# Moving the low-part weight split of the first two second-FFN units of each layer from the Vector engine to GpSimd

A Trainium2 kernel in raw Bass, reviewed for correctness before it was run.

## The reference

~~~python
import math
import jax, jax.numpy as jnp
from jax import lax
import numpy as np
D_MODEL = 1024
BATCH = 1
SEQ = 256
DEPTH = 2
DEC_BATCH = 8
DEC_SEQ = 1
PAST_LEN = 2048
PAGE_SIZE = 128
POOL_WIDTH = D_MODEL // 2
LRU_WIDTH = D_MODEL - POOL_WIDTH
MIX_WIDTH = POOL_WIDTH + LRU_WIDTH
IN_WIDTH = POOL_WIDTH + 2 * LRU_WIDTH
POOL_WINDOWS = (2, 4, 8, 16)
N_POOL_GROUPS = len(POOL_WINDOWS)
POOL_GROUP_DIM = POOL_WIDTH // N_POOL_GROUPS
POOL_BUF = max(POOL_WINDOWS) - 1
N_LRU_HEADS = 8
LRU_HEAD_DIM = LRU_WIDTH // N_LRU_HEADS
CONV_WIDTH = 4
LRU_C = 8.0
D_FF = 128 * int(round(8 * D_MODEL / 3 / 128))
N_MOD = 9
ALPHA = (2 * DEPTH) ** 0.25
BETA = (8 * DEPTH) ** -0.25
LN_EPS = 1e-5
kernel_name = "hybrid_pool_rglru_macaron_deepnorm_step"
def layer_norm(x, g, b):
    xf = x.astype(jnp.float32)
    mu = jnp.mean(xf, -1, keepdims=True)
    var = jnp.mean(jnp.square(xf - mu), -1, keepdims=True)
    y = (xf - mu) * lax.rsqrt(var + LN_EPS)
    return (y * g.astype(jnp.float32) + b.astype(jnp.float32)).astype(x.dtype)
def modulate(x, shift, scale):
    return x * (1.0 + scale[:, None, :]) + shift[:, None, :]
def swiglu(h, w_gu, w_down):
    gu = jnp.einsum('bld,df->blf', h, w_gu)
    g, u = jnp.split(gu, 2, axis=-1)
    return jnp.einsum('blf,fd->bld', jax.nn.silu(g) * u, w_down)
def pool_mixer(u, buf, pos0, w_pool, pool_scale):
    B, L, _ = u.shape
    z = jnp.concatenate([buf.astype(u.dtype), u], axis=1)
    cs = jnp.cumsum(z.astype(jnp.float32), axis=1)
    cs = jnp.pad(cs, ((0, 0), (1, 0), (0, 0)))
    end = cs[:, POOL_BUF + 1:]
    pos = pos0 + jnp.arange(L)
    means = []
    for g, w in enumerate(POOL_WINDOWS):
        sl = slice(g * POOL_GROUP_DIM, (g + 1) * POOL_GROUP_DIM)
        start = cs[:, POOL_BUF + 1 - w: POOL_BUF + 1 - w + L, sl]
        cnt = jnp.minimum(pos + 1, w).astype(jnp.float32)[None, :, None]
        means.append((end[..., sl] - start) / cnt)
    pooled = jnp.concatenate(means, axis=-1).astype(u.dtype) - u
    pooled = pooled.reshape(B, L, N_POOL_GROUPS, POOL_GROUP_DIM)
    y = jnp.einsum('blgc,gcd->blgd', pooled, w_pool).reshape(B, L, POOL_WIDTH)
    return y * pool_scale, z[:, -POOL_BUF:]
def causal_conv(v, buf, conv_w, conv_b):
    L = v.shape[1]
    z = jnp.concatenate([buf.astype(v.dtype), v], axis=1)
    y = conv_b + sum(z[:, k:k + L] * conv_w[k] for k in range(CONV_WIDTH))
    return y, z[:, -(CONV_WIDTH - 1):]
def rglru(xc, h0, w_a, b_a, w_x, b_x, lam):
    B, L, _ = xc.shape
    xh = xc.reshape(B, L, N_LRU_HEADS, LRU_HEAD_DIM)
    r = jax.nn.sigmoid(jnp.einsum('blhi,hij->blhj', xh, w_a).reshape(B, L, LRU_WIDTH) + b_a)
    i = jax.nn.sigmoid(jnp.einsum('blhi,hij->blhj', xh, w_x).reshape(B, L, LRU_WIDTH) + b_x)
    log_a = -LRU_C * r.astype(jnp.float32) * jax.nn.softplus(-lam.astype(jnp.float32))
    a = jnp.exp(log_a)
    mult = jnp.sqrt(-jnp.expm1(2.0 * log_a))
    bx = mult * (i * xc).astype(jnp.float32)
    def step(h, inp):
        a_t, b_t = inp
        h = a_t * h + b_t
        return h, h
    hT, hs = lax.scan(step, h0.astype(jnp.float32), (jnp.swapaxes(a, 0, 1), jnp.swapaxes(bx, 0, 1)))
    return jnp.swapaxes(hs, 0, 1).astype(xc.dtype), hT.astype(h0.dtype)
def layer(x, c, st_pool, st_conv, st_h, pos0,
          w_ada, b_ada, ffn1_wgu, ffn1_wdown, w_in, w_out, w_pool, pool_scale,
          conv_w, conv_b, w_rg_a, b_rg_a, w_rg_x, b_rg_x, lru_lambda,
          ffn2_wgu, ffn2_wdown, ln_g, ln_b):
    B = x.shape[0]
    mod = (jax.nn.silu(c) @ w_ada + b_ada).reshape(B, N_MOD, D_MODEL)
    s1, sc1, g1, s2, sc2, g2, s3, sc3, g3 = [mod[:, k] for k in range(N_MOD)]
    h = modulate(x, s1, sc1)
    x = layer_norm(ALPHA * x + 0.5 * (1.0 + g1)[:, None] * swiglu(h, ffn1_wgu, ffn1_wdown), ln_g[0], ln_b[0])
    h = modulate(x, s2, sc2)
    proj = jnp.einsum('bld,de->ble', h, w_in)
    u_pool = proj[..., :POOL_WIDTH]
    u_lru = proj[..., POOL_WIDTH:POOL_WIDTH + LRU_WIDTH]
    u_gate = proj[..., POOL_WIDTH + LRU_WIDTH:]
    y_pool, new_pool = pool_mixer(u_pool, st_pool, pos0, w_pool, pool_scale)
    xc, new_conv = causal_conv(u_lru, st_conv, conv_w, conv_b)
    y_lru, new_h = rglru(xc, st_h, w_rg_a, b_rg_a, w_rg_x, b_rg_x, lru_lambda)
    y_lru = y_lru * jax.nn.gelu(u_gate)
    mix = jnp.einsum('ble,ed->bld', jnp.concatenate([y_pool, y_lru], axis=-1), w_out)
    x = layer_norm(ALPHA * x + (1.0 + g2)[:, None] * mix, ln_g[1], ln_b[1])
    h = modulate(x, s3, sc3)
    x = layer_norm(ALPHA * x + 0.5 * (1.0 + g3)[:, None] * swiglu(h, ffn2_wgu, ffn2_wdown), ln_g[2], ln_b[2])
    return x, new_pool, new_conv, new_h
def setup_inputs(seed: int = 0) -> dict:
    key = jax.random.key(seed)
    ks = jax.random.split(key, 32)
    f32 = jnp.float32
    n = lambda k, s, sc: jax.random.normal(k, s, f32) * sc
    u = jax.random.uniform(ks[20], (DEPTH, LRU_WIDTH), f32, 0.9, 0.999)
    s = u ** (1.0 / LRU_C)
    lam = jnp.log(s) - jnp.log1p(-s)
    return {
        "x_prompt": n(ks[0], (BATCH, SEQ, D_MODEL), 1.0),
        "x_sample": n(ks[1], (DEC_BATCH, DEC_SEQ, D_MODEL), 1.0),
        "state_pool": n(ks[2], (DEPTH, DEC_BATCH, POOL_BUF, POOL_WIDTH), 1.0),
        "state_conv": n(ks[3], (DEPTH, DEC_BATCH, CONV_WIDTH - 1, LRU_WIDTH), 1.0),
        "state_rglru": n(ks[4], (DEPTH, DEC_BATCH, LRU_WIDTH), 0.5),
        "c_prompt": n(ks[5], (BATCH, D_MODEL), 1.0),
        "c_sample": n(ks[6], (DEC_BATCH, D_MODEL), 1.0),
        "w_ada": n(ks[7], (DEPTH, D_MODEL, N_MOD * D_MODEL), 0.1 * D_MODEL ** -0.5),
        "b_ada": n(ks[8], (DEPTH, N_MOD * D_MODEL), 0.01),
        "ffn1_wgu": n(ks[9], (DEPTH, D_MODEL, 2 * D_FF), D_MODEL ** -0.5),
        "ffn1_wdown": n(ks[10], (DEPTH, D_FF, D_MODEL), BETA * D_FF ** -0.5),
        "w_in": n(ks[11], (DEPTH, D_MODEL, IN_WIDTH), D_MODEL ** -0.5),
        "w_out": n(ks[12], (DEPTH, MIX_WIDTH, D_MODEL), BETA * MIX_WIDTH ** -0.5),
        "w_pool": n(ks[13], (DEPTH, N_POOL_GROUPS, POOL_GROUP_DIM, POOL_GROUP_DIM), POOL_GROUP_DIM ** -0.5),
        "pool_scale": 1.0 + n(ks[14], (DEPTH, POOL_WIDTH), 0.1),
        "conv_w": n(ks[15], (DEPTH, CONV_WIDTH, LRU_WIDTH), CONV_WIDTH ** -0.5),
        "conv_b": n(ks[16], (DEPTH, LRU_WIDTH), 0.01),
        "w_rg_a": n(ks[17], (DEPTH, N_LRU_HEADS, LRU_HEAD_DIM, LRU_HEAD_DIM), LRU_HEAD_DIM ** -0.5),
        "b_rg_a": n(ks[18], (DEPTH, LRU_WIDTH), 0.01),
        "w_rg_x": n(ks[19], (DEPTH, N_LRU_HEADS, LRU_HEAD_DIM, LRU_HEAD_DIM), LRU_HEAD_DIM ** -0.5),
        "b_rg_x": n(ks[21], (DEPTH, LRU_WIDTH), 0.01),
        "lru_lambda": lam,
        "ffn2_wgu": n(ks[22], (DEPTH, D_MODEL, 2 * D_FF), D_MODEL ** -0.5),
        "ffn2_wdown": n(ks[23], (DEPTH, D_FF, D_MODEL), BETA * D_FF ** -0.5),
        "ln_g": 1.0 + n(ks[24], (DEPTH, 3, D_MODEL), 0.02),
        "ln_b": n(ks[25], (DEPTH, 3, D_MODEL), 0.02),
    }
def reference(x_prompt, x_sample, state_pool, state_conv, state_rglru, c_prompt, c_sample,
              w_ada, b_ada, ffn1_wgu, ffn1_wdown, w_in, w_out, w_pool, pool_scale,
              conv_w, conv_b, w_rg_a, b_rg_a, w_rg_x, b_rg_x, lru_lambda,
              ffn2_wgu, ffn2_wdown, ln_g, ln_b):
    bp = x_prompt.shape[0]
    dt = x_prompt.dtype
    zero_pool = jnp.zeros((bp, POOL_BUF, POOL_WIDTH), dt)
    zero_conv = jnp.zeros((bp, CONV_WIDTH - 1, LRU_WIDTH), dt)
    zero_h = jnp.zeros((bp, LRU_WIDTH), dt)
    xp, xs = x_prompt, x_sample
    pool_p, conv_p, h_p, pool_s, conv_s, h_s = [], [], [], [], [], []
    for l in range(DEPTH):
        wl = (w_ada[l], b_ada[l], ffn1_wgu[l], ffn1_wdown[l], w_in[l], w_out[l], w_pool[l], pool_scale[l],
              conv_w[l], conv_b[l], w_rg_a[l], b_rg_a[l], w_rg_x[l], b_rg_x[l], lru_lambda[l],
              ffn2_wgu[l], ffn2_wdown[l], ln_g[l], ln_b[l])
        xp, npool, nconv, nh = layer(xp, c_prompt, zero_pool, zero_conv, zero_h, 0, *wl)
        pool_p.append(npool); conv_p.append(nconv); h_p.append(nh)
        xs, npool, nconv, nh = layer(xs, c_sample, state_pool[l], state_conv[l], state_rglru[l], PAST_LEN, *wl)
        pool_s.append(npool); conv_s.append(nconv); h_s.append(nh)
    return (xp, xs,
            jnp.stack(pool_p), jnp.stack(conv_p), jnp.stack(h_p),
            jnp.stack(pool_s), jnp.stack(conv_s), jnp.stack(h_s))
_drawn_inputs = setup_inputs
def setup_inputs(seed=0):
    import zlib
    import numpy as np
    out = dict(_drawn_inputs(seed))
    spreads = {}
    factors = {'b_rg_a': 26.194, 'b_rg_x': 8.0}
    for name, (base, spread) in spreads.items():
        noise = np.random.default_rng([zlib.crc32(name.encode()), seed]).standard_normal(out[name].shape)
        drawn = base * np.exp(spread * noise) if base else spread * noise
        out[name] = __import__('jax').numpy.asarray(drawn.astype(out[name].dtype))
    for name, factor in factors.items():
        out[name] = (out[name] * factor).astype(out[name].dtype)
    return out
~~~

## The kernel before

This version passed the check below.

Parts that the change does not touch are left out, as marked.

~~~python
from contextlib import ExitStack
import concourse.bass as bass
from concourse import mybir
from concourse.alu_op_type import AluOpType as ALU
ACT = mybir.ActivationFunctionType
F32 = mybir.dt.float32
F32R = mybir.dt.float32r
AX_X = mybir.AxisListType.X
P = 128
SLOTS = 3
ADA_SLOTS = 4
WINDOWS = (2, 4, 8, 16)
class Own:
    def __init__(self, eng, sem):
        self.eng, self.sem, self.n = eng, sem, 0
    def did(self, ins):
        ins.then_inc(self.sem, 1)
        self.n += 1
    def wait(self):
        self.eng.wait_ge(self.sem, self.n)
    def then(self, ins):
        self.did(ins)
        self.wait()
def trunk(nc: bass.Bass, x_prompt, x_sample, state_pool, state_conv, state_rglru, c_prompt, c_sample,
# ... lines 25 to 27 left out
    DEPTH, D, _ = w_in.shape
    TP = x_prompt.shape[1]
    B = x_sample.shape[0]
    T = TP + B
    DT = D // P
    FT = ffn1_wdown.shape[1] // P
    WT = pool_scale.shape[1] // P
    BUF = state_pool.shape[2]
    CW = conv_w.shape[1]
    NMOD = w_ada.shape[2] // D
    HD = w_rg_a.shape[2]
    C = 1 + B
    ALPHA = (2 * DEPTH) ** 0.25
    EPS = 1e-5 / ALPHA ** 2
    LRU_C = 8.0
    assert (DEPTH, TP, B, DT, FT, WT, CW, HD, BUF) == (2, 256, 8, 8, 21, 4, 4, 64, 15)
    UP_UNITS, DOWN_UNITS, IN_UNITS, OUT_UNITS = FT, 12, 6, 6
    UNITS = 2 * (UP_UNITS + DOWN_UNITS) + IN_UNITS + OUT_UNITS
    UP = (0, UP_UNITS + DOWN_UNITS + IN_UNITS + OUT_UNITS)
    DOWN = (UP[0] + UP_UNITS, UP[1] + UP_UNITS)
    IN = DOWN[0] + DOWN_UNITS
    OUT = IN + IN_UNITS
    ALL_UNITS = DEPTH * UNITS
    OUT_PLAN = [(0, 2, 0), (2, 3, 0), (5, 3, 0), (0, 2, 1), (2, 3, 1), (5, 3, 1)]
    def width(g):
        u = g % UNITS
        if OUT <= u < UP[1]:
            return 4 * OUT_PLAN[u - OUT][1] * P
        if DOWN[0] <= u < IN or u >= DOWN[1]:
# ... lines 57 to 59 left out
    CHUNKS = 4
    HALVES = 2
    VECTORS = DEPTH * NMOD
    AFTER = {2: 9, 3: 15, 4: 20, 5: 26, 9: 57, 10: 65, 12: 85, 13: 93, 14: 101}
    FIRST_HALF = {AFTER[a]: a for a in AFTER}
    LOAD_BEHIND = {2: (4, 4), 3: (15, 16), 4: (21, 22), 5: (26, 27), 6: (32, 33), 7: (38, 38), 8: (45, 46),
                   9: (50, 51), 10: (63, 64), 11: (71, 72), 12: (82, 83), 13: (91, 92), 14: (99, 100), 15: (107, 108),
                   16: (116, 116), 17: (123, 124)}
    BEHIND = {}
# ... lines 69 to 71 left out
    SLICE = 2 * P
    SLICES = D // SLICE
    N_BIAS = 3
    N_ROWS = 9
    N_HEADS = 5
    STATS = 3 * DEPTH
    MODS = 3 * DT + 2
    HIGHS = 3 * (DT + 1) + 2
    with ExitStack() as ctx:
        def sb(name, shape, dt=F32, c=ctx):
            return c.enter_context(nc.sbuf_tensor(name, shape, dt))
        def sem(name):
            return ctx.enter_context(nc.semaphore(name))
        raw = sb("raw", [P, SLOTS, 16 * P])
        w_hi = sb("w_hi", [P, SLOTS, 16 * P], F32R)
        w_lo = sb("w_lo", [P, SLOTS, 16 * P], F32R)
        ada_raw = sb("ada_raw", [P, ADA_SLOTS, 2 * D])
        x = sb("x", [P, DT, T])
# ... lines 90 to 151 left out
        bank = [ctx.enter_context(nc.psum_tensor(f"bank{i}", [P, 512], F32)) for i in range(8)]
        MEAN, VAR = 4, 5
        ROWS = 2
        GATES = ((0, 0, 4), (0, 1, 5), (1, 0, 0), (1, 1, 1), (0, 2, 2), (0, 3, 3), (1, 2, 0), (1, 3, 1))
# ... lines 156 to 165 left out
        PSC, CB, BA, BX, LAM = 0, 5, 6, 7, 8
# ... lines 167 to 169 left out
        param_landed = [sem(f"param_landed{l}") for l in range(DEPTH)]
        w_landed = [sem(f"w_landed{i}") for i in range(SLOTS)]
        ada_landed = [sem(f"ada_landed{i}") for i in range(ADA_SLOTS)]
        stored = sem("stored")
        rows_stored = sem("rows_stored")
        y_stored = sem("y_stored")
        consts = sem("consts")
        lo_split = sem("lo_split")
        units_done = sem("units_done")
        tile_done = sem("tile_done")
# ... lines 180 to 183 left out
        pick_ready = sem("pick_ready")
        hi_split = sem("hi_split")
        gate_done = sem("gate_done")
        h_hi_done = sem("h_hi_done")
# ... lines 188 to 249 left out
        ada_view = w_ada.rearrange("l (j k p) (v d) -> l v j p k d", j=CHUNKS, p=P, v=NMOD)
        def ready(eng, g):
            eng.wait_ge(lo_split, g + 1)
        block = ctx.enter_context(nc.Block())
        @block.sync
        def _(sync):
            def load_unit(g):
                l, u, slot = g // UNITS, g % UNITS, g % SLOTS
                if g >= SLOTS:
                    ready(sync, g - SLOTS)
                if u < DOWN[0] or UP[1] <= u < DOWN[1]:
                    f = int(u >= UP[1])
                    half = raw[:, slot].rearrange("p (h k c) -> p h k c", h=2, c=P)
                    for h in range(2):
                        sync.dma_start(half[:, h], gu_view[f][l, h, u - UP[f]]).then_inc(w_landed[slot], 16)
                elif u < IN or u >= DOWN[1]:
                    f = int(u >= DOWN[1])
                    pair, third = divmod(u - DOWN[f], 3)
                    dst = raw[:, slot].rearrange("p (k c) -> p k c", c=2 * P)
                    for a, b in ((0, 4), (4, 7)):
                        sync.dma_start(dst[:, a:b], down_view[f][l, third, pair, :, a:b])\
                            .then_inc(w_landed[slot], 16)
                elif u < OUT:
                    dst = raw[:, slot].rearrange("p (k c) -> p k c", c=2 * P)
                    for k in (0, 4):
                        sync.dma_start(dst[:, k:k + 4], in_view[l, u - IN, :, k:k + 4]).then_inc(w_landed[slot], 16)
                else:
                    m, n, kh = OUT_PLAN[u - OUT]
                    dst = raw[:, slot, 0:4 * n * P].rearrange("p (k c) -> p k c", c=n * P)
                    for k in (0, 2):
                        sync.dma_start(dst[:, k:k + 2],
# ... lines 281 to 311 left out
        def _(pool):
# ... lines 313 to 315 left out
            pool.memset(cT[:], 0.0).then_inc(consts, 1)
            pool.memset(eps[:], EPS).then_inc(consts, 1)
            pool.memset(wg[:], 0.0).then_inc(consts, 1)
            for g, w in enumerate(WINDOWS):
                pool.memset(inv_head[:, g, w - 1:16], 1.0 / w).then_inc(consts, 1)
                for t in range(w - 1):
                    pool.memset(inv_head[:, g, t:t + 1], 1.0 / (t + 1)).then_inc(consts, 1)
            n = 6 + WT + sum(w - 1 for w in WINDOWS)
            pool.wait_ge(consts, n)
            pool.affine_select(out=ident[:], in_=ident[:], compare_op=ALU.not_equal, fill=1.0, base=0,
                               pattern=[[-1, P]], channel_multiplier=1).then_inc(consts, 1)
            def load(l, dst, src):
                pool.dma_start(dst, src).then_inc(param_landed[l], 16)
            lw = lambda a, l: a[l].rearrange("(r c) -> r c", c=P)
            nb, nl = NMOD * DT, 3 * DT
            def load_bias(l):
                for dst, src in ((p_rows[l][0:nb, :], lw(b_ada, l)),
                                 (p_rows[l][nb:nb + nl, :], ln_g[l].rearrange("i (r c) -> (i r) c", c=P)),
                                 (p_rows[l][nb + nl:nb + 2 * nl, :], ln_b[l].rearrange("i (r c) -> (i r) c", c=P))):
                    pool.dma_start(dst, src).then_inc(bias_landed, 16)
            def load_rows(l):
                load(l, q_rows[l][0:WT, :], lw(pool_scale, l))
                load(l, q_rows[l][WT:5 * WT, :], conv_w[l].rearrange("k (r c) -> (k r) c", c=P))
                for i, a in ((5, conv_b), (6, b_rg_a), (7, b_rg_x), (8, lru_lambda)):
                    load(l, q_rows[l][i * WT:(i + 1) * WT, :], lw(a, l))
                load(l, st_rows[l][0:B * BUF, :], state_pool[l].rearrange("b t d -> (b t) d"))
                load(l, r_rows[l][0:B * (CW - 1), :], state_conv[l].rearrange("b t d -> (b t) d"))
                load(l, r_rows[l][24:24 + B, :], state_rglru[l])
            def load_heads(l):
                pool.dma_start(wp[:], w_pool[l].rearrange("g c d -> c g d")).then_inc(heads_landed, 16)
                for k, a in enumerate((w_rg_a, w_rg_x)):
                    for e in range(2):
                        heads = a[l].rearrange("(m e) i j -> e i m j", e=2)[e]
                        pool.dma_start(wg[HD * e:HD * (e + 1), k, :, HD * e:HD * (e + 1)], heads)\
                            .then_inc(heads_landed, 16)
            load_bias(0)
            ready(pool, 1)
            load_rows(0)
            load_bias(1)
            load_rows(1)
            ready(pool, 5)
            load_heads(0)
            for l in range(DEPTH):
                pool.dma_start(pool_sample[l, :, 0:BUF - 1], state_pool[l, :, 1:BUF]).then_inc(stored, 16)
                pool.dma_start(conv_sample[l, :, 0:CW - 2], state_conv[l, :, 1:CW - 1]).then_inc(stored, 16)
            def finish_x(l, i):
                n = l * 3 + i
                pool.wait_ge(rstd_ready, n + 1)
                ready(pool, l * UNITS + (IN, UP[1], UNITS)[i] + 2)
                for m in range(DT):
                    pool.wait_ge(less_mean, n * DT + m + 1)
                    pool.tensor_tensor(x[:, m], z[:, m], rstd[:], ALU.mult).then_inc(x_scaled, 1)
                    pool.wait_ge(x_scaled, n * DT + m + 1)
                    pool.tensor_scalar(x[:, m], x[:, m], ln_g_of(l, i)[:, m:m + 1], ln_b_of(l, i)[:, m:m + 1],
                                       ALU.mult, ALU.add).then_inc(x_ready, 1)
            for l in range(DEPTH):
                finish_x(l, 0)
                if l + 1 < DEPTH:
                    pool.wait_ge(gate_mm, 2 * WT)
                    pool.wait_ge(pool_mm, WT)
                    load_heads(l + 1)
                finish_x(l, 1)
                pool.wait_ge(rows_ready, l + 1)
                a = BUF + B
                for dst, lo, hi in ((pool_prompt[l, 0], 32 - a, 32 - B), (pool_sample[l, :, BUF - 1], 32 - B, 32),
                                    (conv_prompt[l, 0], 64 - B - (CW - 1), 64 - B),
                                    (conv_sample[l, :, CW - 2], 64 - B, 64),
                                    (h_prompt[l], 96 - B - 1, 96 - B), (h_sample[l], 96 - B, 96)):
                    pool.dma_start(dst, s_rows[lo:hi, :]).then_inc(rows_stored, 16)
                if l + 1 < DEPTH:
                    finish_x(l, 2)
            pool.wait_ge(stored, DEPTH * 2 * 16)
            pool.wait_ge(rows_stored, DEPTH * 6 * 16)
        N_CONSTS = 7 + WT + sum(w - 1 for w in WINDOWS)
        @block.tensor
        def _(pe):
            def transpose_rows(out, rows):
                return pe.transpose(out, rows, ident[0:rows.shape[0], 0:rows.shape[0]])
            pe.wait_ge(consts, N_CONSTS)
            pe.wait_ge(c_silu, 1)
            for m in range(DT):
                t = transpose_rows(bank[0][:, m * C:(m + 1) * C], c_rows[:, m * P:(m + 1) * P])
            t.then_inc(init_out, 1)
            pe.wait_ge(x_landed, 32)
            for m in range(DT):
                b = bank[1 + m % 4]
                if m >= 4:
                    if m % 2:
                        pe.wait_ge(init_read_act, (m - 3) // 2)
                    else:
                        pe.wait_ge(init_read, (m - 4) // 2 + 2)
                for a in range(TP // P):
                    transpose_rows(b[:, a * P:(a + 1) * P], x_rows[:, a, m * P:(m + 1) * P])
                transpose_rows(b[:, TP:T], xs_rows[:, m * P:(m + 1) * P]).then_inc(init_out, 1)
            pe.wait_ge(bias_landed, N_BIAS * 16)
            transpose_rows(bank[5][:, 0:120], p_rows[0][0:120, :]).then_inc(bias_out, 1)
            def product(out, hi, lo, r_hi, r_lo, start, stop, done=None):
                pe.matmul(out, hi, r_hi, start=start, stop=False)
                pe.matmul(out, hi, r_lo, start=False, stop=False)
                mm = pe.matmul(out, lo, r_hi, start=False, stop=stop)
                if stop and done is not None:
                    mm.then_inc(done, 1)
                return mm
            def weight(slot, i):
                return w_hi[:, slot, i * P:(i + 1) * P], w_lo[:, slot, i * P:(i + 1) * P]
            def stat(out, w, src, start, stop):
                return pe.matmul(out[:, 0:T], w[:], src, start=start, stop=stop)
            def vector_half(a, h):
                b = bank[6 + a % 2]
                if h == 0:
                    if a < 4:
                        pe.wait_ge(prep_read, 4)
                        pe.wait_ge(slice_read, 2 * SLICES)
                    else:
                        pe.wait_ge(mod_read, a - 3)
                for c in (2 * h, 2 * h + 1):
                    pe.wait_ge(ada_landed[c], (a + 1) * 16)
# ... lines 433 to 466 left out
            def products(l, f, k):
                g0 = l * UNITS + UP[f]
                pe.wait_ge(m_ready, l * MODS + f * (DT + 2 + DT) + k + 1)
                for j in range(2):
                    product(bank[2 * j][:, 0:T], *weight((g0 + j) % SLOTS, k), m_hi[:, k], m_lo[:, k],
                            k == 0, k == DT - 1, gate_done)
                    product(bank[2 * j + 1][:, 0:T], *weight((g0 + j) % SLOTS, DT + k), m_hi[:, k], m_lo[:, k],
                            k == 0, k == DT - 1, units_done)
            def slices(q):
# ... lines 476 to 492 left out
            def first_units():
                slices(0)
                pe.wait_ge(init_read, 1 + DT // 2)
                pe.wait_ge(init_read_act, DT // 2)
                ready(pe, 0)
                for q in range(1, SLICES):
                    slices(q)
                    if q == 1:
                        ready(pe, 1)
                    products(0, 0, 2 * q - 2)
                    products(0, 0, 2 * q - 1)
                products(0, 0, DT - 2)
                products(0, 0, DT - 1)
            def up_phase(l, f, vector):
                g0 = l * UNITS + UP[f]
                if l == 0 and f == 0:
                    first_units()
                else:
                    ready(pe, g0 + 1)
                    for k in range(DT):
                        products(l, f, k)
                if vector is not None:
                    vector_turn(vector)
                for n in range(2, UP_UNITS):
                    g, turn = g0 + n, (2 * l + f) * FT + n
                    b = 2 * (n % 3)
                    ready(pe, g)
                    if n >= 3:
                        pe.wait_ge(gate_read, turn - 2)
                    for k in range(DT):
                        product(bank[b][:, 0:T], *weight(g % SLOTS, k), m_hi[:, k], m_lo[:, k],
                                k == 0, k == DT - 1, gate_done)
                    if n >= 3:
                        pe.wait_ge(up_read, turn - 2)
                    for k in range(DT):
                        product(bank[b + 1][:, 0:T], *weight(g % SLOTS, DT + k), m_hi[:, k], m_lo[:, k],
                                k == 0, k == DT - 1, units_done)
                    if l == 0 and f == 0 and n in (5, 7):
# ... lines 531 to 538 left out
            def down_phase(l, f):
                n = l * 3 + 2 * f
                h0_turn = (2 * l + f) * FT
                for pair in range(4):
                    for third in range(3):
                        g = l * UNITS + DOWN[f] + 3 * pair + third
                        ready(pe, g)
                        pe.wait_ge(h_ready, h0_turn + 7 * (third + 1))
                        if third == 0:
# ... lines 548 to 551 left out
                        for i in range(2):
# ... lines 553 to 556 left out
                            for k in range(7):
                                mm = product(bank[2 * (pair % 2) + i][:, 0:T], *weight(g % SLOTS, 2 * k + i),
                                             h_hi[:, 7 * third + k], h_lo[:, 7 * third + k],
                                             third == 0 and k == 0, third == 2 and k == 6)
# ... lines 561 to 599 left out
            def mixer(l, vector):
                g0 = l * UNITS + IN
                ready(pe, g0)
                ready(pe, g0 + 1)
                for k in range(DT):
                    pe.wait_ge(m_ready, l * MODS + DT + k + 1)
                    for u in range(2):
                        for i in range(2):
                            mm = product(bank[2 * u + i][:, 0:T], *weight((g0 + u) % SLOTS, 2 * k + i),
                                         m_hi[:, k], m_lo[:, k], k == 0, k == DT - 1,
                                         units_done if i else None)
                vector_turn(vector)
                for u in range(2, IN_UNITS):
                    if u == 5:
# ... lines 614 to 622 left out
                        pe.wait_ge(sig_done, l * (2 * WT) + 2)
                    ready(pe, g0 + u)
                    if u in (3, 4):
                        pe.wait_ge(up_copied, l * 2 + (u - 2))
                    for i in range(2):
                        for k in range(DT):
                            mm = product(bank[2 * (u % 3) + i][:, 0:T], *weight((g0 + u) % SLOTS, 2 * k + i),
                                         m_hi[:, k], m_lo[:, k], k == 0, k == DT - 1)
                    mm.then_inc(units_done, 1)
# ... lines 632 to 637 left out
                vector_whole(gap)
                g0 = l * UNITS + OUT
                pe.wait_ge(ypool_done, l * WT + WT)
                pe.wait_ge(gates_read, l * 2 + 2)
                for i, (m0, w, kh) in enumerate(OUT_PLAN):
                    ready(pe, g0 + i)
                    if i == 1:
                        vector_turn(gap)
# ... lines 646 to 649 left out
                    for m in range(w):
                        for k in range(4):
                            mm = product(bank[m0 + m][:, 0:T], *weight((g0 + i) % SLOTS, k * w + m),
                                         m_hi[:, 4 * kh + k], m_lo[:, 4 * kh + k],
                                         kh == 0 and k == 0, kh == 1 and k == 3)
# ... lines 655 to 681 left out
        def _(act):
# ... lines 683 to 688 left out
            def split(g):
                if g >= ALL_UNITS:
                    return
                n = width(g)
                act.wait_ge(w_landed[g % SLOTS], (g // SLOTS + 1) * 32)
                if g >= SLOTS:
                    act.wait_ge(units_done, g - 2)
                act.activation(w_hi[:, g % SLOTS, 0:n], raw[:, g % SLOTS, 0:n], ACT.Copy).then_inc(hi_split, 1)
            def vector_copy(a):
                act.wait_ge(ada_used, (a + 1) * CHUNKS)
                act.activation(part[:], bank[6 + a % 2][:, 0:SLICE], ACT.Copy).then_inc(part_ready, 1)
            def beside(g):
                if g - 1 in FIRST_HALF:
                    vector_copy(FIRST_HALF[g - 1])
            def square(out, src, ready, count):
                act.wait_ge(ready, count)
                act.activation(out, src, ACT.Square).then_inc(squared, 1)
            def deviation(n):
# ... lines 707 to 731 left out
            def up_phase(l, f):
                for n in range(UP_UNITS):
                    g, turn = l * UNITS + UP[f] + n, (2 * l + f) * FT + n
                    if n:
                        split(g + 2)
# ... lines 737 to 741 left out
            def down_phase(l, f):
                k, tiles = (2 * l + f) * 2, (l * 3 + 2 * f) * DT
                for i in range(DOWN_UNITS):
                    g = l * UNITS + DOWN[f] + i
                    split(g + 2)
                    beside(g - 1)
# ... lines 748 to 760 left out
            def mixer(l, vector):
                g0 = l * UNITS + IN
                vector_copy(vector)
                for i in range(IN_UNITS):
# ... lines 765 to 797 left out
                act.activation(m_hi[:, 0:WT], z[:, 0:WT], ACT.Copy).then_inc(m_hi_done, 1)
                g0 = l * UNITS + OUT
                split(g0 + 1)
                vector_copy(vector + 1)
# ... lines 802 to 837 left out
            for l in range(DEPTH):
                down_phase(l, 0)
                split(l * UNITS + IN + 2)
                high(l, 1)
                mixer(l, l * NMOD + S3)
                split(l * UNITS + UP[1] + 2)
                high(l, 2)
                vector_copy(l * NMOD + G3)
                up_phase(l, 1)
                down_phase(l, 1)
                if l + 1 < DEPTH:
                    split((l + 1) * UNITS + 2)
                    high(l + 1, 0)
                    vector_copy(11)
# ... lines 852 to 861 left out
        def _(dve):
# ... lines 863 to 872 left out
            def split(g):
                if g >= ALL_UNITS:
                    return
                n = width(g)
                dve.wait_ge(hi_split, g + 1)
                dve.tensor_tensor(w_lo[:, g % SLOTS, 0:n], raw[:, g % SLOTS, 0:n],
                                  w_hi[:, g % SLOTS, 0:n].bitcast(F32), ALU.subtract).then_inc(lo_split, 1)
            def finish_vector(a):
                l, v = a // NMOD, a % NMOD
# ... lines 882 to 921 left out
            def slice_low(q):
                for m in (2 * q, 2 * q + 1):
                    dve.wait_ge(m_hi_done, m + 1)
                    dve.tensor_tensor(m_lo[:, m], sq[:, m], m_hi[:, m].bitcast(F32), ALU.subtract)\
                       .then_inc(m_ready, 1)
            def residual(tiles, gate, base, done):
# ... lines 928 to 937 left out
            def subtract_mean(a):
                t = slice(a, a + 2)
                dve.tensor_tensor(z[:, t, 0:TP], z[:, t, 0:TP],
                                  bank[MEAN][:, 0:TP].unsqueeze(1).broadcast_to([P, 2, TP]), ALU.subtract)\
                   .then_inc(less_mean, 2)
            def normalise(l, i, late):
# ... lines 944 to 952 left out
                def low(m):
                    dve.wait_ge(m_hi_done, first + (m + 2 if m else 1))
                    return dve.scalar_tensor_tensor(m_lo[:, m, 0:TP], sq[:, m, 0:TP], coef[:, 1, m, 0:1],
                                                    m_hi[:, m, 0:TP].bitcast(F32), ALU.add, ALU.subtract)
                samples = sq[:, :, TP:T]
                full(0)
# ... lines 959 to 964 left out
                dve.wait_ge(m_hi_done, first + 2)
                dve.tensor_tensor(m_lo[:, :, TP:T], samples, m_hi[:, :, TP:T].bitcast(F32), ALU.subtract)\
                   .then_inc(m_ready, 1)
                full(1)
# ... lines 969 to 1018 left out
            def up_phase(l, f):
                for n in range(UP_UNITS):
                    g, turn = l * UNITS + UP[f] + n, (2 * l + f) * FT + n
                    if n:
                        split(g + 2)
# ... lines 1024 to 1037 left out
                    dve.wait_ge(h_hi_done, turn + 1)
                    dve.tensor_tensor(h_lo[:, n], h_full[:], h_hi[:, n].bitcast(F32), ALU.subtract)\
                       .then_inc(h_ready, 1)
            def down_phase(l, f):
                gate, k, n, s = (G1, G3)[f], 2 * l + f, l * 3 + 2 * f, l * 14 + f * 9
                nxt = (l, 1) if f == 0 else (l + 1, 0)
                for i in range(DOWN_UNITS):
                    g = l * UNITS + DOWN[f] + i
                    split(g + 2)
                    beside(g - 1)
# ... lines 1048 to 1064 left out
                    if i == 7:
                        dve.wait_ge(shift_out, k + 1)
                        shift = wide(bank[MEAN][:, 0:T], 2)
                        for a in (0, 2):
                            dve.tensor_tensor(z[:, a:a + 2], z[:, a:a + 2], shift, ALU.subtract).then_inc(centred, 1)
                        for a in (4, 6):
                            own.did(dve.tensor_tensor(z[:, a:a + 2], x[:, a:a + 2], shift, ALU.subtract))
                    if i == 8:
                        dve.wait_ge(units_done, g + 1)
# ... lines 1074 to 1084 left out
                residual([(6, 2)], gate, z, evicted)
                dve.wait_ge(units_done, l * UNITS + DOWN[f] + DOWN_UNITS)
                residual([(7, 3)], gate, z, evicted)
            def variance(l, i):
                n = l * 3 + i
                dve.wait_ge(mean_squared, n // 3 * 2 + n % 3 // 2 + 1)
                dve.wait_ge(var_out, n + 1)
                dve.tensor_tensor(rstd[:], bank[VAR][:, 0:T], h_full[:], ALU.subtract).then_inc(var_ready, 1)
                own.did(dve.tensor_tensor(z[:, :, TP:T], z[:, :, TP:T],
                                          bank[MEAN][:, TP:T].unsqueeze(1).broadcast_to([P, DT, B]), ALU.subtract))
                subtract_mean(0)
                dve.wait_ge(less_mean, n * DT + 2)
            def mixer(l, vector):
# ... lines 1098 to 1130 left out
                def windows():
# ... lines 1132 to 1134 left out
                    for g, w in enumerate(WINDOWS):
                        sums = (win_a, win_b)[g % 2][:, g, BUF:BUF + TP]
                        own.did(dve.scalar_tensor_tensor(z[:, g, 0:TP], sums, 1.0 / w, up[:, g, BUF:BUF + TP],
                                                         ALU.mult, ALU.subtract))
                    own.wait()
                    for g, w in enumerate(WINDOWS):
# ... lines 1141 to 1144 left out
                    own.did(dve.tensor_tensor(z[:, 0:WT, 0:16], z[:, 0:WT, 0:16], up[:, :, BUF:BUF + 16],
                                              ALU.subtract))
                    for g, w in enumerate(WINDOWS):
                        o = dve.scalar_tensor_tensor(z[:, g, TP:T], small[:, g], 1.0 / w, us[:, l, g, :, BUF],
                                                     ALU.mult, ALU.subtract)
                        if g < WT - 1:
                            own.did(o)
                    o.then_inc(pooled_ready, 1)
                g0 = l * UNITS + IN
                for i in range(4):
                    if i:
                        split(g0 + i + 2)
                    if i < 2:
                        dve.wait_ge(units_done, g0 + i + 1)
                        own.did(dve.tensor_copy(up[:, 2 * i, BUF:BUF + T], bank[2 * i][:, 0:T]))
                        dve.tensor_copy(up[:, 2 * i + 1, BUF:BUF + T], bank[2 * i + 1][:, 0:T]).then_inc(up_copied, 1)
                own.wait()
                dve.wait_ge(ul_copied, l * 2 + 1)
                convolve((0, 1))
                dve.wait_ge(ul_copied, l * 2 + 2)
                own.then(dve.tensor_copy(uls[:, l, :, :, CW - 1], ul[:, :, CW - 1 + TP:]))
                convolve_samples()
                convolve((2, 3))
                finish_vector(vector)
                window_sums()
                windows()
                g0 = l * UNITS + OUT
                split(g0)
                first = highs(l, 3)
                dve.wait_ge(sig_done, (l + 1) * (2 * WT))
                own.did(dve.tensor_tensor(ig[:], ig[:], xc[:], ALU.mult))
                dve.wait_ge(decay_done, (l + 1) * (2 * WT))
                own.then(dve.tensor_tensor(rg[:], av[:], av[:], ALU.mult))
                dve.scalar_tensor_tensor(tt[:], rg[:], 1.0, tt[:], ALU.add, ALU.mult).then_inc(ratio_ready, 1)
                own.did(dve.tensor_tensor(hs[:, :, TP:T], av[:, :, TP:T], h0[:, l], ALU.mult))
                dve.wait_ge(m_hi_done, first + 1)
                dve.tensor_tensor(m_lo[:, 0:WT], z[:, 0:WT], m_hi[:, 0:WT].bitcast(F32), ALU.subtract)\
                   .then_inc(m_ready, 1)
                split(g0 + 1)
                dve.wait_ge(root_done, l + 1)
                own.then(dve.tensor_tensor(ig[:], ig[:], rg[:], ALU.mult))
                for m in range(WT):
                    own.did(dve.tensor_tensor_scan(hs[:, m, 0:TP], av[:, m, 0:TP], ig[:, m, 0:TP], 0.0,
                                                   ALU.mult, ALU.add))
                own.then(dve.tensor_tensor(hs[:, :, TP:T], hs[:, :, TP:T], ig[:, :, TP:T], ALU.add))
                own.wait()
                finish_vector(vector + 1)
                split(g0 + 2)
                dve.wait_ge(gelu_done, l + 1)
                dve.tensor_tensor(z[:, WT:], z[:, WT:], hs[:], ALU.mult).then_inc(ylru_done, 1)
                split(g0 + 3)
                dve.wait_ge(m_hi_done, first + 2)
                dve.tensor_tensor(m_lo[:, WT:], z[:, WT:], m_hi[:, WT:].bitcast(F32), ALU.subtract)\
                   .then_inc(m_ready, 1)
                split(g0 + 4)
                split(g0 + 5)
                tiles_done = l * 7 + 1
                dve.wait_ge(tile_done, tiles_done + 1)
                residual([(0, 0)], G2, x, evicted)
                dve.wait_ge(units_done, g0 + 4)
                residual([(1, 1)], G2, x, evicted)
                n = l * 3 + 1
                dve.wait_ge(evicted, n * DT + 2)
                own.did(dve.tensor_tensor(zsum[:], z[:, 0], z[:, 1], ALU.add))
                split(g0 + 6)
                for m in (2, 3, 4, 5, 6, 7):
                    if m in (4, 7):
                        dve.wait_ge(units_done, g0 + (5 if m == 4 else 6))
                    else:
                        tiles_done += 1
                        dve.wait_ge(tile_done, tiles_done + 1)
                    residual([(m, m)], G2, x, evicted)
                    if m < 5:
                        dve.wait_ge(evicted, n * DT + m + 1)
                        own.wait()
                        own.did(dve.tensor_tensor(zsum[:], zsum[:], z[:, m], ALU.add))
                dve.wait_ge(mean_out, n + 1)
                dve.wait_ge(evicted, (n + 1) * DT)
                for a in range(0, DT, 2):
                    dve.tensor_tensor(z[:, a:a + 2], z[:, a:a + 2], wide(bank[MEAN][:, 0:T], 2), ALU.subtract)\
                       .then_inc(less_mean, 2)
                coefficients(l, 2)
                split(g0 + 7)
                dve.wait_ge(less_mean, (n + 1) * DT)
            dve.wait_ge(bias_out, 1)
            take_bias(0, bank[5][:, 0:120])
            own.wait()
            slice_input(0)
            split(0)
            slice_low(0)
            slice_input(1)
            split(1)
            slice_low(1)
            for q in range(2, SLICES):
                slice_input(q)
                slice_low(q)
            split(2)
            up_phase(0, 0)
            for l in range(DEPTH):
                down_phase(l, 0)
                variance(l, 0)
                normalise(l, 0, (2, 4, 6))
                split(l * UNITS + IN + 2)
                mixer(l, l * NMOD + S3)
                normalise(l, 1, ())
                split(l * UNITS + UP[1] + 2)
                up_phase(l, 1)
                down_phase(l, 1)
                variance(l, 2)
                if l + 1 < DEPTH:
                    normalise(l, 2, (2, 4, 6))
                    split((l + 1) * UNITS + 2)
                    up_phase(l + 1, 0)
            n = STATS - 1
            dve.wait_ge(std_ready, n + 1)
            dve.reciprocal(rstd[:], rstd[:]).then_inc(rstd_ready, 1)
            dve.wait_ge(rstd_ready, n + 1)
            for m in range(DT):
                if m in (2, 4, 6):
                    subtract_mean(m)
                    dve.wait_ge(less_mean, n * DT + m + 2)
                dve.scalar_tensor_tensor(x[:, m], z[:, m], ln_g_of(1, 2)[:, m:m + 1], rstd[:], ALU.mult, ALU.mult)\
                   .then_inc(scaled, 1)
            for j in range(2):
                dve.wait_ge(fin_out, 2 * j + 2)
                dve.tensor_copy(x_rows[:, :, 2 * j * P:(2 * j + 2) * P].rearrange("p a (i d) -> p i a d", i=2),
                                bank[j][:].rearrange("p (i a d) -> p i a d", i=2, a=2)).then_inc(fin_read, 1)
            for j in range(2):
                dve.wait_ge(fin_out, 4 * j + 4)
                dve.tensor_copy(ys_rows[:, 4 * j * P:(4 * j + 4) * P], bank[6 + j][0:B, :]).then_inc(fin_read, 1)
_INS = ['x_prompt', 'x_sample', 'state_pool', 'state_conv', 'state_rglru', 'c_prompt', 'c_sample', 'w_ada', 'b_ada',
        'ffn1_wgu', 'ffn1_wdown', 'w_in', 'w_out', 'w_pool', 'pool_scale', 'conv_w', 'conv_b', 'w_rg_a', 'b_rg_a',
        'w_rg_x', 'b_rg_x', 'lru_lambda', 'ffn2_wgu', 'ffn2_wdown', 'ln_g', 'ln_b']
def kernel(**inputs):
    import numpy as _np
    import concourse.bacc as _bacc
    from concourse import mybir as _mybir
    from concourse.bass_utils import run_bass_kernel_spmd as _run
    depth, decs, buf, width = inputs['state_pool'].shape
    cw1 = inputs['state_conv'].shape[2]
    outs = [tuple(inputs['x_prompt'].shape), tuple(inputs['x_sample'].shape), (depth, 1, buf, width),
            (depth, 1, cw1, width), (depth, 1, width), (depth, decs, buf, width), (depth, decs, cw1, width),
            (depth, decs, width)]
    nc = _bacc.Bacc("TRN2", target_bir_lowering=False, num_devices=1)
    arrays, args = {}, []
    for name in _INS:
        a = _np.ascontiguousarray(inputs[name])
        arrays[f"in_{name}_dram"] = a
        args.append(nc.dram_tensor(f"in_{name}_dram", a.shape, _mybir.dt.from_np(a.dtype), kind="ExternalInput").ap())
    for i, shape in enumerate(outs):
        args.append(nc.dram_tensor(f"out_{i}_dram", shape, _mybir.dt.float32, kind="ExternalOutput").ap())
# ... lines 1296 to 1299 left out
~~~

## The change

Near the end of the mixer the Vector engine carries the residuals, the mean subtraction and the coefficient work, plus the low-part split of the next FFN's first two weight units. The change hands those two splits to the Pool engine, which is idle at that point. A helper `low_part(g)` waits for the high part and for all earlier low parts, then computes `raw - w_hi` into `w_lo` and raises `lo_split` as before. Consumers of `lo_split` stay unchanged.

~~~diff
--- before.py
+++ after.py
@@ -367,14 +367,22 @@
                     pool.tensor_tensor(x[:, m], z[:, m], rstd[:], ALU.mult).then_inc(x_scaled, 1)
                     pool.wait_ge(x_scaled, n * DT + m + 1)
                     pool.tensor_scalar(x[:, m], x[:, m], ln_g_of(l, i)[:, m:m + 1], ln_b_of(l, i)[:, m:m + 1],
                                        ALU.mult, ALU.add).then_inc(x_ready, 1)
+            def low_part(g):
+                n = width(g)
+                pool.wait_ge(hi_split, g + 1)
+                ready(pool, g - 1)
+                pool.tensor_tensor(w_lo[:, g % SLOTS, 0:n], raw[:, g % SLOTS, 0:n],
+                                   w_hi[:, g % SLOTS, 0:n].bitcast(F32), ALU.subtract).then_inc(lo_split, 1)
             for l in range(DEPTH):
                 finish_x(l, 0)
                 if l + 1 < DEPTH:
                     pool.wait_ge(gate_mm, 2 * WT)
                     pool.wait_ge(pool_mm, WT)
                     load_heads(l + 1)
+                for g in (l * UNITS + UP[1], l * UNITS + UP[1] + 1):
+                    low_part(g)
                 finish_x(l, 1)
                 pool.wait_ge(rows_ready, l + 1)
                 a = BUF + B
                 for dst, lo, hi in ((pool_prompt[l, 0], 32 - a, 32 - B), (pool_sample[l, :, BUF - 1], 32 - B, 32),
@@ -1205,9 +1213,8 @@
                 residual([(1, 1)], G2, x, evicted)
                 n = l * 3 + 1
                 dve.wait_ge(evicted, n * DT + 2)
                 own.did(dve.tensor_tensor(zsum[:], z[:, 0], z[:, 1], ALU.add))
-                split(g0 + 6)
                 for m in (2, 3, 4, 5, 6, 7):
                     if m in (4, 7):
                         dve.wait_ge(units_done, g0 + (5 if m == 4 else 6))
                     else:
@@ -1223,9 +1230,8 @@
                 for a in range(0, DT, 2):
                     dve.tensor_tensor(z[:, a:a + 2], z[:, a:a + 2], wide(bank[MEAN][:, 0:T], 2), ALU.subtract)\
                        .then_inc(less_mean, 2)
                 coefficients(l, 2)
-                split(g0 + 7)
                 dve.wait_ge(less_mean, (n + 1) * DT)
             dve.wait_ge(bias_out, 1)
             take_bias(0, bank[5][:, 0:120])
             own.wait()
~~~

## The check

The check is the build for the chip, then a run in the instruction-level simulator with its race detector on. The run must end, and the outputs must be finite and agree with the reference within bounds. The ways it can end:

A. it passes
B. a data race: two accesses to the same memory (SBUF, PSUM or DRAM) that nothing orders, a PSUM bank conflict among them
C. a semaphore race: a wait that different increments can meet, or an increment or clear that is not ordered with a wait and can change what the wait sees
D. deadlock or hang: instructions wait on each other for ever, whether the build finds the cycle, the simulator stops, or the run times out
E. NaN or inf turns up in an output or on the way
F. wrong values: finite, but they differ from the reference by more than the check allows
G. a read of memory that was never written or still holds another tile's data, or an access out of bounds
H. the build refuses the kernel: no space, an operand or instruction that the hardware rules do not allow, or a check of the builder such as low-precision accumulation
I. the chip stops the program with an error

## The review, before the run

**Which units move.** `OUT_UNITS` is 6, so `g0 + 6` and `g0 + 7` in the mixer are `UP[1]` and `UP[1] + 1`. Each layer has 78 units with `IN` = 33, `OUT` = 39 and `UP[1]` = 45. Layer 0 moves units 45 and 46; layer 1 moves 123 and 124. No unit is split twice or skipped, so the final count of `lo_split` is unchanged.

**`lo_split`, the place that deserves the least trust.** It was raised only by the Vector engine, in unit order, so `lo_split >= g + 1` meant that units 0 to g were done. Now two engines raise it. For layer 0 the Vector engine brings it to 45, Pool should bring it to 46 and 47, and the Vector engine's `split(l * UNITS + UP[1] + 2)` (unit 47) brings it to 48.

- Vector before Pool is ordered: `ready(pool, g - 1)` makes Pool wait for 45, then for 46.
- Pool before Vector needs an edge from unit 46's Pool increment to the Vector split of unit 47. That split waits only for `hi_split >= 48`.
- Behind `hi_split` 48, ScalarE waits for `w_landed` of unit 47 and `units_done >= 45`. The load of unit 47 waits `ready(sync, 44)`, which is `lo_split >= 45`. The 45 units done are 0 to 44. Neither needs Pool's 46 or 47.
- The Vector engine's path there is residuals, mean subtraction, `coefficients` and `normalise(l, 1, ())`. The shown waits (`units_done`, `tile_done`, `mean_out`, `evicted`, `less_mean`, `m_hi_done`) come from PE, ScalarE or the Vector engine itself.
- Pool's next signal after `low_part` is `x_scaled` in `finish_x(l, 1)`. That call first waits `ready(pool, UP[1] + 2)`, so it sits behind the Vector split and cannot order it.

The Vector increment for unit 47 is therefore concurrent with both Pool increments. Three waits become ambiguous:

- PE's `ready(pe, g0 + 1)` in `up_phase` asks for 47. Pool's unit 45 plus the Vector engine's unit 47 can meet it, with `w_lo` of unit 46 unwritten.
- Sync's load of unit 48 asks for 46. The Vector increment alone can meet it while Pool still reads `raw` slot 0 for unit 45.
- Pool's own second wait for 46 has the same ambiguity.

In likely timing Pool finishes well before the Vector engine leaves `normalise`, so values would come out right. A detector that judges order rather than timing should still object. The rest of the code gives each engine its own counter, for example `init_read` and `init_read_act`.

**`w_lo` reuse.** Pool writes slot 0 for unit 45 after `hi_split >= 46`. ScalarE raised that after `units_done >= 43`, so PE's reads of unit 42 are finished. Safe.

**`raw` and `w_hi` reads.** `hi_split` orders both behind the landed DMA and the ScalarE copy. Safe against reading too early.

**Lost transitive order.** PE no longer learns of Vector progress from counts 46 and 47, but `products` waits on `m_ready`, raised in `normalise`. Unit 47's wait for 48 still covers banks 4 and 5. `z` was last read by ScalarE before the `m_hi_done` waits. The visible cases are safe.

**Deadlock.** Pool now waits for the `hi_split` of units 45 and 46 between `finish_x(l, 0)` and `finish_x(l, 1)`. Those need weight loads and OUT products, none of which needs `finish_x(l, 1)`. The heads wait stays ahead of it. No cycle found.

**Legality and numerics.** All operands are in SBUF, so GpSimd's lack of a PSUM port does not matter. Operands match in shape and partitions, `width(g)` covers the full 2048 columns of an up unit, and the subtraction is the same. An F32R output from GpSimd is new here, a small build risk.

Chances: A 0.19, B 0.07, C 0.66, D 0.02, E 0.01, F 0.02, G 0.01, H 0.02, I 0.00.

Forecast: C.

## The result

The version failed with a semaphore race.

~~~text
SemaphoreRace: DVE (I-11266) increments semaphore 115:lo_split from 47 to 48 and is not ordered after SP (I-262)'s wait for it >= 46, which can be met by Pool (I-784) (incremented it to 46) and also by this update: on hardware the wait may pass after either.
~~~

## The repair

A later version passed the same check. Against the failing version:

~~~diff
--- before.py
+++ after.py
@@ -1247,18 +1247,19 @@
             split(2)
             up_phase(0, 0)
             for l in range(DEPTH):
                 down_phase(l, 0)
                 variance(l, 0)
                 normalise(l, 0, (2, 4, 6))
                 split(l * UNITS + IN + 2)
                 mixer(l, l * NMOD + S3)
                 normalise(l, 1, ())
+                ready(dve, l * UNITS + UP[1] + 1)
                 split(l * UNITS + UP[1] + 2)
                 up_phase(l, 1)
                 down_phase(l, 1)
                 variance(l, 2)
                 if l + 1 < DEPTH:
                     normalise(l, 2, (2, 4, 6))
                     split((l + 1) * UNITS + 2)
                     up_phase(l + 1, 0)
             n = STATS - 1
~~~

## Why

**The fault.** Before the change only the Vector engine raised `lo_split`, once per unit and in unit order. A value of g + 1 therefore meant that units 0 to g were done. `ready` relies on this: `eng.wait_ge(lo_split, g + 1)`.

The change gives two units per layer to Pool. `UNITS` is 78 and `UP[1]` is 45, so layer 0 moves units 45 and 46 and layer 1 moves 123 and 124. The next unit, 47 (125 in layer 1), stays on the Vector engine as `split(l * UNITS + UP[1] + 2)`.

`low_part` orders one side of the hand-over. `ready(pool, g - 1)` makes Pool wait until the Vector engine has brought the count to 45.

The return is not ordered. The Vector engine's `split` waits only for `dve.wait_ge(hi_split, g + 1)`, and none of the visible lines puts it behind Pool's two increments.

**The arithmetic of the message.** The message shows Pool taking the count to 46, which by the code is unit 45, and the Vector engine taking it from 47 to 48, which is unit 47 of layer 0. The step from 46 to 47, which the message does not print, is then Pool's unit 46.

SP's wait for 46 fits `load_unit(48)`, where `ready(sync, g - SLOTS)` is `ready(sync, 45)`. Some SP lines are left out, so another SP wait for 46 cannot be excluded.

The wait should mean that Pool has finished with `raw` slot 0, since 45 % 3 = 48 % 3 = 0. Without an order, the Vector increment could instead be the one that takes 45 to 46. That is the tool's "can be met by Pool (I-784) (incremented it to 46) and also by this update". The order was favourable in this run; the report concerns the missing edge.

**The repair.** The one added line is `ready(dve, l * UNITS + UP[1] + 1)`, a wait for 47 in layer 0 and 125 in layer 1, before the split of unit 47 or 125.

Until that split the Vector engine has supplied only the increments up to 45 in layer 0. A count of 47 can then come only from both Pool increments. The Vector increment to 48 is ordered after them, and a waiter for 46 or 47 can be met only by Pool. Layer 1 follows the same arithmetic.

This cures the fault: it adds a real wait on the engine that could run ahead, and the old meaning of `lo_split` holds again. It closes no cycle in the visible code, because `low_part` needs nothing that follows that wait on the Vector engine. The repaired version passed.

**What has nothing to do with it.** The subtraction in `low_part`, its `hi_split` wait and the removal of `split(g0 + 6)` and `split(g0 + 7)` remain unchanged in the passing version. GpSimd writing the F32R tile `w_lo` is therefore accepted by the build.

**What is not settled.** The tool names one pair. Other waits share the ambiguity by the code, among them Pool's own second wait for 46, PE's wait for 47 and SP's wait for 47 in `load_unit(49)`, but no message about them is shown. How far ahead Pool was in time is not shown either.

## On a chip

It could do harm if Pool fell behind: the load of unit 48 could overwrite `raw` slot 0 before Pool has finished reading it, or PE could use slot 1 of `w_lo` with stale data (unit 43's in the first 1536 columns, an earlier unit's in the rest), giving wrong values. This rests on the code's slot arithmetic and on the Trainium skill's "Trainium Architecture — The Big Picture", which states that engines run in parallel and synchronise only through semaphores. In the simulated order Pool came first, so the harm depends on timing and was not run on a chip.

## The review in hindsight

The review named the fault and chose the right letter. The deciding step was to check the hand-over in both directions. After accepting `ready(pool, g - 1)`, it asked what holds back the Vector split of unit 47, found "That split waits only for `hi_split >= 48`", and followed that through ScalarE and the loads down to `lo_split >= 45`.

Its second listed wait is the kind the tool reported: "Sync's load of unit 48 asks for 46. The Vector increment alone can meet it". Its expectation that Pool would come first in time also agrees with the counts in the message.

One flaw is real but did not affect the forecast. "Three waits become ambiguous" is an undercount. `load_unit(49)` calls `ready(sync, 46)`, a wait for 47, which Pool's unit 45 and the Vector engine's unit 47 can meet together while Pool still needs `raw` slot 1.

## What to carry to other kernels

When some increments of a counting semaphore move to a second engine, check the hand-over in both directions: if a count is still to mean that all earlier units are done, the new engine's increments must be ordered after the old one's earlier ones, and the old one's next increment after the new one's. A wait on the input of the work, such as `hi_split` here, does not by itself order the increments of its output counter. A run whose increments happened in the intended order does not show that the order is enforced; look for the wait that enforces it.
